# A change to a kernel

A Trainium2 kernel in raw Bass. Each change is traced through the code before it is run; then its result is given, and at the end why.

## The inputs

From the reference program:

~~~python
D_MODEL = 1024
BATCH = 1
SEQ = 256
DEPTH = 2
DEC_BATCH = 8
DEC_SEQ = 1
PAST_LEN = 2048
PAGE_SIZE = 128
MIX_DIM = 2 * D_MODEL
RWKV_DIM = MIX_DIM // 2
RWKV_HEAD = 64
RWKV_HEADS = RWKV_DIM // RWKV_HEAD
DECAY_LORA = 64
AAA_LORA = 64
GATE_LORA = 160
RWKV_PROJ = 3 * RWKV_DIM + DECAY_LORA + AAA_LORA + GATE_LORA
RWKV_GN_EPS = 64e-5
SC_DIM = MIX_DIM // 4
SC_WIDTH = 3
SC_PROJ = 3 * SC_DIM
SSM_DIM = MIX_DIM // 4
SSM_HEADDIM = 64
SSM_HEADS = SSM_DIM // SSM_HEADDIM
SSM_GROUPS = 2
SSM_STATE = 128
SSM_CONV = 4
SSM_CONV_DIM = SSM_DIM + 2 * SSM_GROUPS * SSM_STATE
SSM_PROJ = SSM_DIM + SSM_CONV_DIM + SSM_HEADS
SSD_CHUNK = 128
IN_COLS = RWKV_PROJ + SC_PROJ + SSM_PROJ
D_FF = 2816
NORM_EPS = 1e-6
kernel_name = 'hymba_rwkv7_shortconv_mamba2_macaron_step'
~~~

The reference program's inputs, by name, type and shape:

~~~text
x_prompt: float32 [1, 256, 1024]
x_sample: float32 [8, 1, 1024]
state_rwkv_shift: float32 [2, 8, 3360]
state_rwkv_wkv: float32 [2, 8, 16, 64, 64]
state_sc_buf: float32 [2, 8, 2, 512]
state_ssm_conv: float32 [2, 8, 3, 1024]
state_ssm: float32 [2, 8, 8, 64, 128]
norm_ffn1: float32 [2, 1024]
ffn1_w_in: float32 [2, 1024, 5632]
ffn1_w_out: float32 [2, 2816, 1024]
norm_mix: float32 [2, 1024]
w_in: float32 [2, 1024, 6440]
rwkv_mu: float32 [2, 3360]
rwkv_w0: float32 [2, 1024]
rwkv_w2: float32 [2, 64, 1024]
rwkv_a0: float32 [2, 1024]
rwkv_a2: float32 [2, 64, 1024]
rwkv_g2: float32 [2, 160, 1024]
rwkv_k_k: float32 [2, 1024]
rwkv_k_a: float32 [2, 1024]
rwkv_r_k: float32 [2, 16, 64]
rwkv_ln_w: float32 [2, 1024]
rwkv_ln_b: float32 [2, 1024]
sc_conv_w: float32 [2, 3, 512]
sc_norm: float32 [2, 512]
ssm_conv_w: float32 [2, 4, 1024]
ssm_conv_b: float32 [2, 1024]
ssm_dt_bias: float32 [2, 8]
ssm_A_log: float32 [2, 8]
ssm_D: float32 [2, 8]
ssm_norm: float32 [2, 512]
w_out: float32 [2, 2048, 1024]
norm_ffn2: float32 [2, 1024]
ffn2_w_in: float32 [2, 1024, 5632]
ffn2_w_out: float32 [2, 2816, 1024]
norm_final: float32 [1024]
~~~

## The kernel

This version passes the check below. Parts that the changes do not touch are left out, as marked.

~~~python
from contextlib import ExitStack
import numpy as np
import concourse.bass as bass
from concourse import mybir
F32 = mybir.dt.float32
F32R = mybir.dt.float32r
ALU = mybir.AluOpType
ACT = mybir.ActivationFunctionType
AX = mybir.AxisListType
P = 128
D = 1024
T = 256
NS = 8
N = T + NS
# ... lines 15 to 19 left out
RT = 8
RWKV_PROJ = 3 * D + 64 + 64 + 160
XT = 27
SC = 512
ST = SC // P
# ... lines 25 to 27 left out
MT = 2 * KT
# ... lines 29 to 37 left out
ROWS_B = (("sc_conv_w", 12), ("sc_norm", 4), ("ssm_conv_w", 32), ("ssm_conv_b", 8), ("ssm_norm", 4))
# ... lines 39 to 63 left out
    at, where = 0, {}
# ... lines 65 to 73 left out
class Part:
    def __init__(self, program):
        self.program = program
        self.slot = next(program, None)
    def go(self, slot):
        while self.slot is not None and self.slot <= slot:
            self.slot = next(self.program, None)
    def finish(self):
        while self.slot is not None:
            self.slot = next(self.program, None)
class Stage:
# ... lines 85 to 92 left out
    def s(self, name):
        if name not in self.named:
            self.named[name] = self.sem(name)
        return self.named[name]
    def sb(self, name, shape, dt=F32):
        return self.ctx.enter_context(self.nc.sbuf_tensor(f"{self.tag}_{name}", shape, dt))
# ... lines 99 to 109 left out
class Stream:
    RING = 4
    def __init__(self, st, kp, pieces, halves, raw_ring=4, on_dve=None, buffers=None):
# ... lines 113 to 125 left out
        for n, h in enumerate(halves):
            self.last[h[0]] = n
        for p, dmas in enumerate(pieces):
# ... lines 129 to 171 left out
class Env:
    def const(self, name):
        at, n = CONST_WHERE[name]
        return self.cst[:, at:at + n]
    def col(self, name, i=0, n=1):
        return self.cols[:, COL[name] + i:COL[name] + i + n]
class Norm:
    def __init__(self, st, env, tag, gain, bank, h_hi, h_lo, rs, sq, rt, x_ready=None):
        self.env, self.gain, self.bank, self.x_ready = env, gain, bank, x_ready
# ... lines 181 to 197 left out
    def dve_fold(self, dve):
        dve.wait_ge(self.squared, 1)
        for i, w in enumerate((4, 2, 1)):
# ... lines 201 to 236 left out
class Ffn:
    def __init__(self, st, env, tag, ws, base, norm, place, bank_free, following=None, side=None, mean_after=1):
        self.env, self.ws, self.base, self.norm, self.bank_free = env, ws, base, norm, bank_free
        self.following, self.side, self.mean_after = following, side, mean_after
        at = 0
        self.buf = {}
        for name, shape, dt in FFN_BUFFERS:
            self.buf[name] = place(f"{tag}_{name}", at, shape, dt)
# ... lines 245 to 249 left out
    def pool(self, pool):
        for n in range(self.base, self.base + FFN_OUT):
            if not self.ws.on_dve[n]:
                self.ws.split_lo(pool, n)
    def act(self, act):
        ws, base, buf = self.ws, self.base, self.buf
# ... lines 256 to 264 left out
        for m in range(FT):
            ws.split_hi(act, base + 2 * m + 4)
            silu(m)
            ws.split_hi(act, base + 2 * m + 5)
# ... lines 269 to 273 left out
        for i, n in enumerate(range(FFN_IN, FFN_OUT)):
            ws.split_hi(act, base + n + 4)
# ... lines 276 to 280 left out
    def dve(self, dve):
        ws, base, buf, env, rs = self.ws, self.base, self.buf, self.env, self.norm.rs
        sg, hid, gn, pr, g_hi, g_lo = (buf[k] for k in ("silu_gate", "inner", "gate_normed", "out_scaled", "hid_hi", "hid_lo"))
        dve.wait_ge(self.norm.inverted, 1)
        def gate(m):
            dve.wait_ge(ws.used, base + 2 * m + 1)
# ... lines 287 to 289 left out
        def hidden(m):
            dve.wait_ge(self.silu_done, m + 1)
            dve.wait_ge(ws.used, base + 2 * m + 2)
# ... lines 293 to 299 left out
        for m in range(FT):
            gate(m)
            hidden(m)
            ws.split_lo(dve, base + 2 * m + 5)
# ... lines 304 to 308 left out
        for mt in range(KT):
            n = base + FFN_IN + 6 * (mt // 2) + 4 + mt % 2
# ... lines 311 to 330 left out
    def pe(self, pe):
        ws, base, env, norm = self.ws, self.base, self.env, self.norm
        g_hi, g_lo = self.buf["hid_hi"], self.buf["hid_lo"]
        for n in range(FFN_IN):
# ... lines 335 to 339 left out
            ws.product(pe, base + n, env.ps[:, n % 4, 0:N], norm.h_hi, norm.h_lo, ready=norm.pe_ready(pe) if n == 0 else None)
# ... lines 341 to 344 left out
        for n in range(FFN_IN, FFN_OUT):
# ... lines 346 to 356 left out
            ws.product(pe, base + n, env.ps[:, mt % 4, 0:N], g_hi[:, k0:k0 + kn], g_lo[:, k0:k0 + kn], start=part == 0, stop=part == 2)
class Vectors:
    def __init__(self, st, env, layer, d, place, at):
        self.env = env
        sem = lambda name: st.sem(f"vec_{name}")
        self.rows = place("vector_rows", at, [P, 2, P])
        self.shift = place("shift_rows", at + 1024, [NS, XT * P])
        self.scb = place("sc_rows", at + 14848, [2 * NS, SC])
        self.conv = place("conv_rows", at + 16896, [3 * NS, D])
# ... lines 366 to 382 left out
        for i, name in enumerate(("ssm_dt_bias", "ssm_A_log", "ssm_D")):
# ... lines 384 to 395 left out
    def pe(self, pe):
        env, ps = self.env, self.env.ps
# ... lines 398 to 404 left out
        for m in range(ST):
# ... lines 406 to 411 left out
    def dve(self, dve):
        env, ps = self.env, self.env.ps
# ... lines 414 to 417 left out
        dve.tensor_copy(env.scb[:], ps[:, 4, 256:320].rearrange("p (m j) -> p m j", m=ST)).then_inc(self.copied, 1)
# ... lines 419 to 421 left out
        dve.tensor_scalar(env.omu[:], env.col("rwkv_mu", 0, XT), -1.0, 1.0, ALU.mult, ALU.add).then_inc(self.derived, 1)
        dve.tensor_scalar(env.oka[:], env.col("rwkv_k_a", 0, RT), -1.0, 1.0, ALU.mult, ALU.add).then_inc(self.derived, 1)
        mu = env.col("rwkv_mu", 0, XT).unsqueeze(2).to_broadcast([P, XT, NS])
# ... lines 425 to 428 left out
def load_stage(nc, env, d):
    with Stage(nc, "load") as st:
# ... lines 431 to 436 left out
        with nc.Block() as block:
# ... lines 438 to 445 left out
            def _(pool):
                for i, v in enumerate((NORM_EPS, GN_EPS, 1.0)):
# ... lines 448 to 467 left out
def final_stage(nc, env, d):
    with Stage(nc, "fin") as st:
        sq, rt, rs = st.sb("fin_sq", [P, KT, N]), st.sb("fin_root", [P, N]), st.sb("fin_rs", [P, N])
        gain = env.gains[:, DEPTH * KT:]
        yp, ys = st.sb("y_rows", [P, 2, D]), st.sb("y_sample_rows", [NS, D])
# ... lines 473 to 475 left out
        ps = env.ps
        with nc.Block() as block:
            @block.sync
            def _(sp):
                sp.wait_ge(copied, KT)
                sp.dma_start(d["y_prompt"][0].rearrange("(a p) f -> p a f", p=P), yp[:]).then_inc(stored, 16)
                sp.dma_start(d["y_sample"].rearrange("b a f -> (b a) f"), ys[:]).then_inc(stored, 16)
# ... lines 483 to 504 left out
            def _(dve):
# ... lines 506 to 511 left out
                for k in range(KT):
# ... lines 513 to 515 left out
                    dve.tensor_copy(ys[:, k * P:(k + 1) * P], ps[0:NS, b + 2, 0:P]).then_inc(copied, 1)
# ... lines 517 to 539 left out
def front_stage(nc, env, mix, layer, d):
    with Stage(nc, f"front{layer}") as st:
        s, ps, at = st.s, env.ps, mix.place
        ident, mean, head = env.const("ident"), env.const("mean"), env.const("head")
        neg = env.const("neg")
        half = (slice(0, HS), slice(HS, P))
        A, B, CB, DB, EB = 3, 4, 5, 6, 7
        wi = d["w_in"][layer].rearrange("(k p) c -> p k c", p=P)
        SC0, Z0 = RWKV_PROJ, RWKV_PROJ + SC_PROJ
        X0 = Z0 + 512
        pieces, halves = ffn_pieces(d["ffn1_w_in"], d["ffn1_w_out"], layer, 0)
        base, ffn_count = len(halves), len(pieces)
        halves, tiles = halves + [(ffn_count, 0, 40, KT)], [("tail", 26)]
        pieces.append([((KT, 0, 32), wi[:, :, RWKV_PROJ - 32:RWKV_PROJ]), ((KT, 32, 8), wi[:, :, IN_COLS - 8:IN_COLS])])
        for kind, c0, first, count in (("xbc", X0, 0, 8), ("rwkv", 24 * P, 24, 2), ("z", Z0, 0, 4), ("x", SC0 + 1024, 0, 4),
                                       ("c", SC0 + 512, 0, 4), ("b", SC0, 0, 4), ("rwkv", 8 * P, 8, 8), ("rwkv", 0, 0, 8),
                                       ("rwkv", 16 * P, 16, 8)):
            for i in range(0, count, 2):
                halves += [(len(pieces), off * P, P, KT) for off in range(2)]
                tiles += [(kind, first + i), (kind, first + i + 1)]
# ... lines 560 to 566 stand in the diff
        cum, one_row = at("cum", 7264, [8, T]), at("one_row", 8320, [8, T])
        ctmp = at("c_gate", 9376, [P, 2, N])
        xbc = at("xbc", 12288, [P, 8, 3 + N])
        z, bg = at("z", 20832, [P, 4, N]), at("b_gate", 25056, [P, 4, N])
        hst = at("sample_state", 29280, [P, 4, NS, P])
        outer = at("outer", 45664, [P, NS, P])
        xa = at("xbc_conv", 49760, [P, 8, N])
# ... lines 574 to 587 stand in the diff
        wa2, g2, g2b = at("w2_a2", 0, [P, D]), at("g2", 4096, [P, D]), at("g2_tail", 8192, [32, D])
        nrm = at("kk_norm", 20736, [P, RT, N])
        fac, rk = at("key_factor", 63104, [P, 2, N]), at("r_k", 65216, [P, 2, N])
        lnb = at("ln_bias", 67328, [P, 1])
        r, k, v = mix.xs[:, 0:8], mix.xs[:, 8:16], mix.xs[:, 16:24]
        h_hi, h_lo = st.sb("h_hi", [P, KT, N], F32R), st.sb("h_lo", [P, KT, N], F32R)
        rs = st.sb("norm_rs", [P, N])
        norm1 = Norm(st, env, "ffn1", lambda k: env.gains[:, layer * KT + k:layer * KT + k + 1], EB, h_hi, h_lo,
                     at("ffn1_rs", 75904, [P, N]), at("ffn1_squares", 23232, [P, KT, N]), at("ffn1_root", 31680, [P, N]))
        vec = Vectors(st, env, layer, d, at, 54912)
        norm2 = Norm(st, env, "mix", lambda k: env.col("norm_mix", k), A, h_hi, h_lo, rs, xa, ctmp[:, 0])
        ffn = Ffn(st, env, "ffn1", ws, 0, norm1, at, None, following=norm2, side=vec, mean_after=2)
        norm2.x_ready = ffn.x_added
        zeroed, evicted, kept, last_in = st.sem("zeroed"), st.sem("evicted"), st.sem("kept"), st.sem("last_in")
        shifted, samples = st.sem("shifted"), st.sem("samples_shifted")
        hs_in = d["state_ssm"][layer].rearrange("b (m h) p n -> m (h p) b n", h=2)
        hs_out = d["s_ssm"][layer].rearrange("b (m h) p n -> m (h p) b n", h=2)
        with nc.Block() as block:
# ... lines 606 to 638 left out
            def _(pool):
# ... lines 640 to 644 left out
                ws.split_lo(pool, base)
                ws.split_lo(pool, base + 2)
# ... lines 647 to 671 left out
                for n in range(H):
                    if n >= 4 and not ws.on_dve[base + n]:
                        ws.split_lo(pool, base + n)
# ... lines 675 to 677 left out
            def _(act):
                def gates(p):
# ... lines 680 to 682 left out
                    act.wait_ge(s("lora_ps"), 3 * p + 1)
                    act.activation(mix.cum[:, p, :, 1:C + 1], ps[:, A, 0:T].rearrange("p (c t) -> p c t", c=NCH),
                                   ACT.Sigmoid, bias=env.col("rwkv_w0", p)).then_inc(s("gate_in"), 1)
                    act.activation(mix.sws[:, p], ps[:, A, T:N], ACT.Sigmoid,
                                   bias=env.col("rwkv_w0", p)).then_inc(s("lora_read"), 1)
                    act.wait_ge(s("lora_ps"), 3 * p + 2)
                    act.activation(mix.nb[:, p], ps[:, DB, 0:N], ACT.Sigmoid,
                                   bias=env.col("rwkv_a0", p)).then_inc(s("lora_read"), 1)
                    act.wait_ge(s("lora_ps"), 3 * p + 3)
                    act.activation(mix.g[:, p], ps[:, EB, 0:N], ACT.Copy).then_inc(s("lora_read"), 1)
                def side(act):
# ... lines 694 to 698 left out
                    for slot in range(2, 12):
                        yield slot
                        if slot < 10:
                            i = slot - 2
                            act.wait_ge(evicted, i + 2)
                            act.activation(xa[:, i, 0:T], xbc[:, i, 0:T], ACT.Copy, scale=env.col("ssm_conv_w", i)).then_inc(s("tap0"), 1)
                        if slot >= 4:
                            i = slot - 4
                            act.wait_ge(s("xconv"), 3 * (i + 1))
                            act.activation(xa[:, i, 0:T], xa[:, i, 0:T], ACT.Silu,
                                           bias=env.col("ssm_conv_b", i)).then_inc(s("xa_done"), 1)
                        if slot == 9:
# ... lines 711 to 727 left out
                    act.wait_ge(samples, 1)
# ... lines 729 to 743 left out
                    for m in range(4):
# ... lines 745 to 749 left out
                        for b in range(NS):
                            act.activation(outer[:, b], ps[:, B + b // 4, (b % 4) * P:(b % 4 + 1) * P], ACT.Copy,
# ... lines 752 to 760 left out
                    act.activation(sq, acc, ACT.Square).then_inc(s("sc_sq"), 1)
                    yield 36
                    act.wait_ge(s("y_gated"), 1)
                    act.wait_ge(s("sc_ms"), 1)
                    act.activation(sq, ym, ACT.Square).then_inc(s("ssm_sq"), 1)
                    yield 37
                    act.wait_ge(s("new_ps"), 1)
                    act.activation(sc_rows[:], ps[0:18, A, :], ACT.Copy).then_inc(s("rows_done"), 1)
                    for a in range(2):
                        act.activation(cv_rows[:, a * 512:(a + 1) * 512], ps[0:27, DB + a, :], ACT.Copy).then_inc(s("rows_done"), 1)
                    for a in range(2):
                        yield 37 + a
                        act.wait_ge(s("kk_done"), a + 1)
                        act.activation(nrm[:, 4 * a:4 * a + 4], mix.kkn[:, 4 * a:4 * a + 4], ACT.Square).then_inc(s("kk_sq"), 1)
                    yield 39
                    act.wait_ge(s("rows_done"), 3)
                    act.dma_start(d["p_sc"][layer, 0], sc_rows[0:2, :]).then_inc(s("rows_stored"), 16)
# ... lines 778 to 786 stand in the diff
                            act.activation(nrm[:], nrm[:], ACT.Ln, scale=LN_SCALE).then_inc(s("norm_ln"), 1)
                            act.activation(sc_root[:], sc_root[:], ACT.Ln).then_inc(s("norm_ln"), 1)
                            act.activation(root[:], root[:], ACT.Ln).then_inc(s("norm_ln"), 1)
                            act.wait_ge(s("norm_ln"), 3)
                            act.activation(nrm[:], nrm[:], ACT.Exp, scale=-0.5, bias=lnb[:, 0:1]).then_inc(s("norm_inv"), 1)
# ... lines 792 to 802 stand in the diff
                ws.split_hi(act, 0)
                ws.split_hi(act, 1)
                norm1.act_square(act)
                ws.split_hi(act, 2)
                ws.split_hi(act, 3)
                norm1.act_root(act)
                ffn.act(act)
                norm2.act_square(act)
                norm2.act_root(act)
                act.wait_ge(zeroed, 6)
                more = Part(side(act))
                for n, (kind, m) in enumerate(tiles):
                    more.go(n)
                    ws.split_hi(act, base + n + 4)
                    if kind in ("rwkv", "tail"):
                        q, w = order.index(m), P if kind == "rwkv" else 32
# ... lines 819 to 824 left out
            def _(dve):
                def shift(m):
                    q, w = order.index(m), P if m < XT - 1 else 32
                    dve.wait_ge(kept, q + 1)
                    dve.scalar_tensor_tensor(out=mix.xs[0:w, m, 0:T], in0=prev[0:w, q % 2, 0:T],
                                             scalar=env.col("rwkv_mu", m)[0:w], in1=mix.xs[0:w, m, 0:T],
                                             op0=ALU.mult, op1=ALU.add).then_inc(shifted, 1)
                def shift_samples(m, count):
# ... lines 833 to 835 left out
                    dve.tensor_tensor(mix.xs[:, m:m + count, T:N], mix.xs[:, m:m + count, T:N], env.shift[:, m:m + count],
                                      ALU.add).then_inc(samples, 1)
                def evict(n, kind, m):
                    bank = ps[:, n % 3, 0:N]
                    dve.wait_ge(ws.used, base + n + 1)
# ... lines 841 to 866 left out
                def sample_out(m):
                    dve.wait_ge(s("smp_c"), 2 * m + 2)
                    dve.tensor_reduce(ym[:, m, T:N], outer[:], AX.X, ALU.add).then_inc(s("smp_sum"), 1)
                    dve.wait_ge(s("smp_sum"), m + 1)
                    dve.scalar_tensor_tensor(out=ym[:, m, T:N], in0=xa[:, m, T:N], scalar=env.dcol[:, m:m + 1],
                                             in1=ym[:, m, T:N], op0=ALU.mult, op1=ALU.add).then_inc(s("smp"), 1)
                def side(dve):
# ... lines 874 to 880 left out
                    for i in range(8):
# ... lines 882 to 884 left out
                        done = conv_prompt(dve, s("xconv"), xa[:, i, 0:T], xbc[:, i], lambda j: env.col("ssm_conv_w", 8 * j + i),
# ... lines 886 to 897 left out
                    n = conv_sample(dve, s("smp_conv"), xa[:, :, T:N], outer[:, 0, 0:8 * NS].rearrange("p (m b) -> p m b", b=NS),
                                    [cv[:, :, :, j] for j in range(3)] + [xbc[:, :, 3 + T:3 + N]],
                                    lambda j: env.col("ssm_conv_w", 8 * j, 8))
                    dve.wait_ge(s("smp_conv"), n)
                    dve.tensor_tensor(xa[:, :, T:N], xa[:, :, T:N], env.col("ssm_conv_b", 0, 8).unsqueeze(2).to_broadcast([P, 8, NS]),
# ... lines 903 to 906 left out
                    for c in range(2):
                        dve.tensor_tensor(xdt[:, c], ps[:, B + c, :].rearrange("p (h e) -> p h e", h=8),
# ... lines 909 to 935 left out
                    for m in range(4):
                        dve.scalar_tensor_tensor(out=ym[:, m, 0:T], in0=xa[:, m, 0:T], scalar=env.dcol[:, m:m + 1],
                                                 in1=ps[:, B + m // 2, (m % 2) * T:(m % 2) * T + T], op0=ALU.mult,
# ... lines 939 to 945 left out
                    for i in range(4):
# ... lines 947 to 951 left out
                        dve.wait_ge(s("u_done"), ST)
                        done = conv_prompt(dve, s("uconv"), acc[:, i, 0:T], u[:, i], lambda j: env.col("sc_conv_w", 4 * j + i), 3, done)
                    for m in range(4):
# ... lines 955 to 958 left out
                        if m == 0:
                            scb = env.scb[:].rearrange("p m (b j) -> p m b j", j=2)
                            n = conv_sample(dve, s("smp_sc"), acc[:, :, T:N], scn[:, :, 0:NS], [scb[:, :, :, 0], scb[:, :, :, 1], u[:, :, 2 + T:2 + N]],
                                            lambda j: env.col("sc_conv_w", 4 * j, 4))
                        if m == 1:
# ... lines 964 to 966 left out
                            dve.tensor_tensor(acc, acc, bg[:], ALU.mult).then_inc(s("sc_gated"), 1)
# ... lines 968 to 978 left out
                    dve.tensor_scalar(sc_root[:], ps[:, EB, 0:N], D / SC, NORM_EPS, ALU.mult, ALU.add).then_inc(s("sc_read"), 1)
# ... lines 980 to 982 left out
                    dve.tensor_tensor(ym, ym, z[:], ALU.mult).then_inc(s("y_gated"), 1)
                    for a in range(2):
                        yield 36 + a
                        dve.wait_ge(s("y_gated"), 1)
                        dve.wait_ge(samples, 2)
                        c = slice(4 * a, 4 * a + 4)
                        dve.tensor_tensor(mix.kkn[:, c], k[:, c], env.col("rwkv_k_k", 4 * a, 4).unsqueeze(2).to_broadcast([P, 4, N]),
                                          ALU.mult).then_inc(s("kk_done"), 1)
                    yield 38
                    for g in range(2):
                        dve.wait_ge(s("ssm_ms"), g + 1)
                        dve.tensor_scalar(root[:, g], ps[:, B + g, 0:N], D / 256, NORM_EPS, ALU.mult, ALU.add).then_inc(s("ssm_read"), 1)
                    def cumulate(p):
                        if p == 0:
                            dve.wait_ge(s("rows_stored"), 64)
                        dve.wait_ge(s("lora_read"), 3 * (p + 1))
                        dve.wait_ge(s("gate_in"), p + 1)
                        dve.tensor_tensor_scan(mix.cum[:, p].rearrange("p c t -> p (c t)"), env.const("scan"),
                                               mix.cum[:, p].rearrange("p c t -> p (c t)"), 0.0, ALU.mult,
                                               ALU.add).then_inc(s("cum_sum"), 1)
                        if p >= 2:
                            dve.wait_ge(s("k_done"), p - 1)
                        dve.tensor_scalar(fac[:, p % 2], mix.nb[:, p], env.col("rwkv_k_a", p), env.oka[:, p:p + 1],
                                          ALU.mult, ALU.add).then_inc(s("fac_done"), 1)
                        dve.wait_ge(s("fac_done"), p + 1)
                        dve.tensor_tensor(k[:, p], k[:, p], fac[:, p % 2], ALU.mult).then_inc(s("k_done"), 1)
                    def weigh_bonus(p):
                        if p >= 2:
                            dve.wait_ge(s("bonus_ps"), p - 1)
                        dve.wait_ge(s("k_done"), p + 1)
                        if p == 0:
                            dve.wait_ge(samples, 3)
                        dve.scalar_tensor_tensor(out=rk[:, p % 2], in0=r[:, p], scalar=env.col("rwkv_r_k", p), in1=k[:, p],
                                                 op0=ALU.mult, op1=ALU.mult).then_inc(s("rk_done"), 1)
                    def normed_keys(a):
                        c = slice(4 * a, 4 * a + 4)
                        dve.wait_ge(s("norm_inv"), 1)
                        dve.tensor_tensor(mix.kkn[:, c], mix.kkn[:, c], nrm[:, c], ALU.mult).then_inc(s("kkn_done"), 1)
                    def minus_b(a):
                        c = slice(4 * a, 4 * a + 4)
                        dve.wait_ge(s("fac_done"), c.stop)
                        dve.wait_ge(s("kkn_done"), a + 1)
                        dve.scalar_tensor_tensor(out=mix.nb[:, c], in0=mix.kkn[:, c], scalar=-1.0, in1=mix.nb[:, c], op0=ALU.mult,
                                                 op1=ALU.mult).then_inc(s("nb_done"), 1)
                    for slot in range(40, 52):
                        yield slot
                        if slot < 44:
# ... lines 1030 to 1063 stand in the diff
                norm1.dve_fold(dve)
                ws.split_lo(dve, 1)
                ws.split_lo(dve, 3)
                norm1.dve_invert(dve)
                ffn.dve(dve)
                norm2.dve_fold(dve)
                norm2.dve_invert(dve)
                dve.wait_ge(norm2.inverted, 1)
                dve.wait_ge(zeroed, 6)
                dve.wait_ge(vec.derived, 4)
                more = Part(side(dve))
                for n, (kind, m) in enumerate(tiles + [("end", 0)]):
                    if n < H:
                        evict(n, kind, m)
                    if n and tiles[n - 1][0] in ("rwkv", "tail"):
                        before = tiles[n - 1][1]
# ... lines 1080 to 1084 left out
                    if n + 3 < H and ws.on_dve[base + n + 3]:
                        ws.split_lo(dve, base + n + 3)
# ... lines 1087 to 1089 left out
            def _(pe):
# ... lines 1091 to 1096 left out
                def side(pe):
# ... lines 1098 to 1104 left out
                    for c in range(2):
                        for m in range(4):
                            mm = pe.transpose(ps[:, B + c, m * P:(m + 1) * P], xa[:, m, c * P:(c + 1) * P], ident)
# ... lines 1108 to 1119 left out
                    for j in range(5):
# ... lines 1121 to 1133 left out
                        for h in (2 * j - 2, 2 * j - 1):
# ... lines 1135 to 1139 left out
                            y = ps[half[h % 2], B + h // 4, (h // 2 % 2) * T:(h // 2 % 2) * T + T]
# ... lines 1141 to 1150 left out
                    for g in range(2):
# ... lines 1152 to 1157 left out
                        for h in range(2):
                            mm = row_broadcast(B + h, g, 0, h)
# ... lines 1160 to 1178 left out
                    for i in range(ST):
                        mm = pe.matmul(ps[:, EB, 0:N], mean, sq[:, i], start=i == 0, stop=i == ST - 1)
                    mm.then_inc(s("sc_ms"), 1)
                    yield 36
                    pe.wait_ge(s("new_in"), 7)
                    pe.wait_ge(s("smp_c"), 8)
                    pe.wait_ge(s("sc_read"), 1)
                    for i in range(ST):
                        pe.transpose(ps[0:18, A, i * P:(i + 1) * P], scn[:, i], ident)
                    for i in range(8):
                        mm = pe.transpose(ps[0:27, DB + i // 4, (i % 4) * P:(i % 4 + 1) * P], cvn[:, i], ident)
                    mm.then_inc(s("new_ps"), 1)
                    yield 37
                    pe.wait_ge(s("ssm_sq"), 1)
                    pe.wait_ge(s("outer_in"), 4 * NS)
                    for g in range(2):
                        for i in range(2):
                            mm = pe.matmul(ps[:, B + g, 0:N], mean, sq[:, 2 * g + i], start=i == 0, stop=i == 1)
# ... lines 1197 to 1204 stand in the diff
                                pe.wait_ge(s("lr_done"), 3)
                            else:
                                pe.wait_ge(s("lora_read"), 3 * p)
                            pe.matmul(ps[:, A, 0:N], wa2[0:64, c], mix.xs[0:64, 24], start=True, stop=True).then_inc(s("lora_ps"), 1)
                            pe.matmul(ps[:, DB, 0:N], wa2[64:P, c], mix.xs[64:P, 24], start=True, stop=True).then_inc(s("lora_ps"), 1)
                            pe.matmul(ps[:, EB, 0:N], g2[:, c], mix.xs[:, 25], start=True, stop=False)
                            pe.matmul(ps[:, EB, 0:N], g2b[:, c], mix.xs[0:32, 26], start=False, stop=True).then_inc(s("lora_ps"), 1)
                        if slot < 43:
                            for p in (2 * slot - 78, 2 * slot - 77):
                                pe.wait_ge(s("kk_sq"), p // 4 + 1)
                                if p == 0:
                                    pe.wait_ge(s("ssm_read"), 2)
# ... lines 1217 to 1224 stand in the diff
                            if p >= 2:
                                pe.wait_ge(s("bonus_done"), p - 1)
                            pe.matmul(ps[:, B + p % 2, 0:N], head, rk[:, p % 2], start=True, stop=True).then_inc(s("bonus_ps"), 1)
                ffn.pe(pe)
                more = Part(side(pe))
                for n in range(H):
                    if n >= 3:
                        pe.wait_ge(evicted, n - 2)
                    else:
                        pe.wait_ge(ffn.x_added, n + 5)
                    if n == 3:
                        pe.wait_ge(s("dt_in"), 1)
                    ws.product(pe, base + n, ps[0:halves[base + n][2], n % 3, 0:N], h_hi, h_lo,
                               ready=norm2.pe_ready(pe) if n == 0 else None)
                    if n == 1:
# ... lines 1240 to 1244 left out
def mix_stages(nc, env, layer, d):
    mix = Mix()
    with ExitStack() as ctx:
        aligned = lambda a: (a + 31) // 32 * 32
        xs_at = aligned(nc.sbuf_base)
        mix.xs = ctx.enter_context(nc.sbuf_tensor(f"xs_{layer}", [P, XT, N], F32))
        ys_at = aligned(nc.sbuf_base)
        mix.ys = ctx.enter_context(nc.sbuf_tensor(f"y_short_{layer}", [P, MT - RT, N], F32))
        def rounded(name, address, first):
            return nc.alloc_sbuf_tensor_at(f"{name}_{layer}", [P, RT, N], F32R, offset=address + 4 * N * first)
        mix.short_hi, mix.short_lo = rounded("short_hi", xs_at, 8), rounded("short_lo", ys_at, 0)
        mix.y_hi, mix.y_lo = rounded("y_hi", xs_at, 16), rounded("y_lo", xs_at, 0)
        with ExitStack() as zone:
            base = aligned(nc.sbuf_base)
            zone.enter_context(nc.sbuf_tensor(f"zone_{layer}", [P, ZONE // 4], F32))
            def place(name, offset, shape, dt=F32):
                return nc.alloc_sbuf_tensor_at(f"{name}_{layer}", shape, dt, offset=base + offset)
            mix.place = place
            mix.kkn = place("kk_normed", 12288, [P, RT, N])
            mix.cum = place("cum_decay", 29184, [P, RT, NCH, C + 1])
            mix.sws = place("decay_gate_sample", 37504, [P, RT, NS])
            mix.nb = place("minus_b", 37760, [P, RT, N])
            mix.g = place("gate", 46208, [P, RT, N])
            mix.bonus = place("bonus", 54656, [P, RT, N])
# ... lines 1269 to 1274 stand in the diff
    LV, V = len(LEVELS), 5
    KK, DEC, MB, KEY, REC = range(V)
    with Stage(nc, f"back{layer}") as st:
        s, ps, at = st.s, env.ps, mix.place
        base2 = (nc.sbuf_base + 31) // 32 * 32
        def over(name, offset, shape, dt=F32):
            return nc.alloc_sbuf_tensor_at(f"{name}_{layer}", shape, dt, offset=base2 + offset)
        pq = st.sb("decays", [P, 2, 2, NCH, C + 1])
        ar = st.sb("a_r", [P, 4, 2, T])
        bk = st.sb("b_k", [P, 2, 2, T])
        cend = st.sb("chunk_decay", [P, RT, NCH])
        tok = st.sb("tok", [P, 3, 3, 2, P])
        gm = st.sb("products", [P, 3, 4, 4, C])
        lev = st.sb("n_levels", [P, 2, 4, C])
        x = st.sb("inverse", [P, 2, 4, C])
        xt = st.sb("inverse_t", [P, 3, 4, C])
        t1 = st.sb("n_x", [P, 4, C])
        rw = st.sb("gv_a", [P, 2, 4, 2, C])
        uw = st.sb("u_w", [P, 4, 2, C])
        carry = st.sb("carry", [P, NCH, C])
# ... lines 1295 to 1300 stand in the diff
            return mix.bk0 if p == 0 else bk[:, p % 2]
        def a_r(p):
            return mix.ar0 if p == 0 else ar[:, p % 4]
        rows = st.sb("sample_rows", [P, V, NS, HS])
        prod, outer = st.sb("prod", [P, NS, HS]), st.sb("outer", [P, 2, NS, HS])
        sav = st.sb("sample_sa", [P, NS])
        state, fin = st.sb("sample_wkv", [P, 2, NS, HS]), st.sb("final_state", [C, 2, P])
        r, k, v = mix.xs[:, 0:8], mix.xs[:, 8:16], mix.xs[:, 16:24]
        ident, cau, eye2 = env.const("ident"), env.const("cau2"), env.const("eye2")
        first, levels = env.const("first"), env.const("levels")
        half = (slice(0, C), slice(C, P))
        sin = d["state_rwkv_wkv"][layer].rearrange("b (m h) i j -> m (h i) b j", h=2)
        sout = d["s_wkv"][layer].rearrange("b (m h) i j -> m (h i) b j", h=2)
        fout = d["p_wkv"][layer, 0].rearrange("(m h) i j -> m i h j", h=2)
        STEPS = 8
# ... lines 1316 to 1332 left out
        ws = Stream(st, KT, pieces, halves, raw_ring=3, buffers=(
            [at(f"out_raw{i}", o, [P, KT, 2 * P]) for i, o in enumerate((12288, 37760, 29184))],
            [at(f"out_hi{i}", o, [P, KT, P], F32R) for i, o in enumerate((0, 4096, 8192, 20736))],
            [at(f"out_lo{i}", o, [P, KT, P], F32R) for i, o in enumerate((24832, 63104, 67200, 71296))]))
# ... lines 1337 to 1339 left out
        norm3 = Norm(st, env, "ffn2", lambda k: env.col("norm_ffn2", k), 7, over("ffn2_h_hi", 54912, [P, KT, N], F32R),
# ... lines 1341 to 1345 left out
        with nc.Block() as block:
# ... lines 1347 to 1381 left out
            def _(pool):
# ... lines 1383 to 1409 left out
                def short_split_lo(q):
                    pool.wait_ge(s("short_hi"), q + 1)
                    c = slice(2 * q, 2 * q + 2)
                    pool.tensor_tensor(short_lo[:, c], mix.ys[:, c], short_hi[:, c].bitcast(F32), ALU.subtract).then_inc(s("short_lo"), 1)
# ... lines 1414 to 1447 left out
            def _(act):
                def decays(p):
                    if p >= 3:
                        act.wait_ge(s("weighed"), 4 * (p - 2))
                    for i, sign in enumerate((-DECAY, DECAY)):
# ... lines 1453 to 1478 left out
                    act.wait_ge(s("st_ps"), n + 1)
                    act.activation(state_at[:, c], ps[:, EB + c % 2, G0 + c // 2 * C:G0 + c // 2 * C + C], ACT.Copy,
                                   scale=cend[:, p, c:c + 1]).then_inc(s("st_in"), 1)
                def y_copy(p):
                    act.wait_ge(s("y_ps"), p + 1)
                    act.activation(r[:, p, 0:T].rearrange("p (c o t) -> p c o t", c=2, o=2),
                                   ps[:, EB:EB + 2, Y0:Y0 + P].rearrange("p o (c t) -> p c o t", c=2), ACT.Copy).then_inc(s("y_in"), 1)
                def final_copy(p):
                    act.wait_ge(s("fin_ps"), p + 1)
                    if p >= 2:
                        act.wait_ge(s(f"fin{p % 2}_stored"), 16 * (p // 2))
                    act.activation(fin[:, p % 2], ps[0:C, EB, 0:P], ACT.Copy).then_inc(s("fin_in"), 1)
                    act.wait_ge(s("fin_in"), p + 1)
                    act.dma_start(fout[p], fin[:, p % 2].rearrange("i (h j) -> i h j", h=2)).then_inc(s(f"fin{p % 2}_stored"), 16)
                def short_split_hi(q):
# ... lines 1494 to 1499 stand in the diff
                    if p == 0:
                        act.wait_ge(s("key_row_used"), 1)
                    act.activation(v[:, p], dev[:, p], ACT.Square).then_inc(s("dev_sq"), 1)
                def variance(p):
                    act.wait_ge(s("var_ps"), p + 1)
                    act.activation(v[:, p], ps[:, WB, 0:N], ACT.Copy).then_inc(s("var_in"), 1)
                def inverse_roots(first_pair, end, batch):
                    c = slice(first_pair, end)
                    act.wait_ge(s("var_ln"), batch)
                    act.activation(rstd[:, c], v[:, c], ACT.Exp, scale=-0.5).then_inc(s("rstd"), 1)
                def y_split_hi(p):
                    act.wait_ge(s("y_out"), p + 1)
                    act.activation(y_hi[:, p], r[:, p], ACT.Copy).then_inc(s("y_hi"), 1)
                def shift_rows(i):
                    w = min(4, XT - 4 * i) * P
# ... lines 1515 to 1518 left out
                def shift_store(i):
                    c = slice(512 * i, min(512 * i + 512, RWKV_PROJ))
# ... lines 1521 to 1638 left out
            def _(dve):
# ... lines 1640 to 1701 left out
                def gated(p):
                    dve.wait_ge(s("dev_done"), p + 1)
                    dve.wait_ge(s("bonus_gated"), p + 1)
                    dve.scalar_tensor_tensor(out=mix.g[:, p], in0=dev[:, p], scalar=env.col("rwkv_ln_w", p), in1=mix.g[:, p],
                                             op0=ALU.mult, op1=ALU.mult).then_inc(s("dev_gated"), 1)
                def normed(p):
# ... lines 1708 to 1712 left out
                    dve.tensor_tensor(r[:, p], mix.g[:, p], mix.bonus[:, p], ALU.add).then_inc(s("y_out"), 1)
# ... lines 1714 to 1716 left out
                for g in range(RT + 2):
# ... lines 1718 to 1729 left out
                        update(l, 1)
                        step(l, 1)
                        step(l, 2)
                        update(l, 2)
                    if p >= 0:
                        centre(p)
                    if 0 <= l < RT:
                        step(l, 3)
                        step(l, 4)
                        update(l, 3)
                    if p >= 0:
                        gated(p)
                    if g < RT:
                        start(g)
                    if g < 4:
# ... lines 1745 to 1750 stand in the diff
                        step(l, 6)
                        step(l, 7)
                    if g == RT - 1:
                        ws.split_lo(dve, 1)
                    if g == RT:
                        normed(0)
                        normed(1)
                ws.split_lo(dve, 5)
                for p in range(2, EARLY):
                    normed(p)
                y_split_lo(0)
                y_split_lo(1)
                centre(RT - 1)
                gated(RT - 1)
                for p in range(2, EARLY):
# ... lines 1766 to 1787 left out
            def _(pe):
                def turn(p, part):
                    pe.wait_ge(s("masked"), 2 * p + 1 + part)
                    src = [b_k(p)[:, 0], b_k(p)[:, 1]] if part == 0 else [v[:, p], a_r(p)[:, 0]]
                    for i, x0 in enumerate(src):
# ... lines 1793 to 1796 left out
                def gram(p):
# ... lines 1798 to 1800 left out
                    for cp in range(2):
                        for a in range(2):
                            at = (2 * cp + a) * 2 * C
                            for o in range(2):
                                c = slice((2 * cp + o) * C, (2 * cp + o + 1) * C)
# ... lines 1806 to 2048 left out
def trunk(nc, d):
    with ExitStack() as ctx:
        def sb(name, shape, dt=F32):
            return ctx.enter_context(nc.sbuf_tensor(name, shape, dt))
        env = Env()
        env.cst = sb("cst", [P, sum(n for _, n in CONST_WHERE.values())])
        env.x = sb("x", [P, KT, N])
        env.eps = sb("eps", [P, 3])
        env.cols = sb("cols", [P, NCOLS])
        env.omu = sb("one_minus_mu", [P, XT])
        env.oka = sb("one_minus_ka", [P, RT])
        env.shift = sb("shift_state", [P, XT, NS])
        env.scb = sb("sc_state", [P, ST, 2 * NS])
        env.conv = sb("conv_state", [P, 8, 3 * NS])
        env.heads = sb("ssm_heads", [8, 5])
        env.dcol = sb("ssm_d", [P, 4])
        env.gains = sb("gains", [P, (DEPTH + 1) * KT])
        env.ps = ctx.enter_context(nc.psum_tensor("ps", [P, 8, 512], F32))
# ... lines 2067 to 2088 left out
~~~

## The check

Each version is built for the chip and then run in the instruction-level simulator with its race detector on. The run must end, and the outputs must be finite and agree with the reference within bounds. A version can fail by a data race, a semaphore race, a deadlock, NaN or inf, wrong values, a read of memory that it has not written, or a refusal by the build. The simulator fills memory that was never written with NaN and refuses most reads of bytes that still belong to an earlier tile.

## Change 1, to the kernel above

~~~diff
--- before.py
+++ after.py
@@ -560,7 +560,8 @@
                 pieces.append([((KT, 0, 2 * P), wi[:, :, c0 + i * P:c0 + (i + 2) * P])])
         H = len(tiles)
         ws = Stream(st, KT, pieces, halves, raw_ring=3, on_dve={0, *range(1, len(halves), 2),
-                                                                    *range(base + 4, base + 14, 2), *range(base + 48, base + H, 2)})
+                                                                    *range(base + 4, base + 14, 2), *range(base + 26, base + 39, 2),
+                                                                    *range(base + 48, base + H, 2)})
         order = [m for kind, m in tiles if kind in ("rwkv", "tail")]
         xdt = at("xdt", 0, [P, 2, 8, HS])
         dt, dv, da = at("dt", 4096, [8, N]), at("dt_abs", 5152, [8, N]), at("dt_a", 6208, [8, N])
@@ -574,14 +575,13 @@
         u = at("gated", 58208, [P, ST, 2 + N])
         seg, score = at("segments", 62464, [P, 2, 384]), at("scores", 65536, [P, 2, 384])
         sc_rows, cv_rows = at("sc_new_rows", 62464, [18, SC]), at("conv_new_rows", 64512, [27, D])
-        root = at("root", 68608, [P, 2, N])
         btok = at("b_tok", 70720, [P, 2, 2, P])
         tok = at("tok_cum_dt", 72768, [P, 4, 8])
         lastc, dend = at("cum_last", 72896, [P, 8]), at("decay_end", 72928, [P, 2, 8])
         das = at("dt_sample", 72992, [8, 2 * NS])
         spread, xs_dt = at("spread", 73056, [P, 4, 2 * NS]), at("sample_xdt", 73312, [P, 4, NS])
         scn, cvn = at("sc_new", 73440, [P, ST, 18]), at("conv_new", 73728, [P, 8, 27])
-        sc_root = at("sc_root", 76640, [P, N])
+        root, sc_root = mix.root, mix.sc_root
         sq, ym, acc, ctap = xa[:, 4:8], mix.ys[:, 4:8], mix.ys[:, 0:4], scn
         last = mix.last
         prev = st.sb("prev", [P, 2, 1 + N])
@@ -778,9 +778,9 @@
                     act.dma_start(d["s_sc"][layer].rearrange("b j f -> (b j) f"), sc_rows[2:18, :]).then_inc(s("rows_stored"), 16)
                     act.dma_start(d["p_conv"][layer, 0], cv_rows[0:3, :]).then_inc(s("rows_stored"), 16)
                     act.dma_start(d["s_conv"][layer].rearrange("b j f -> (b j) f"), cv_rows[3:27, :]).then_inc(s("rows_stored"), 16)
-                    for p in range(RT):
-                        yield 40 + p
-                        if p == 4:
+                    for p, slot in enumerate((40, 41, 42, 43, 44, 45, 48, 49)):
+                        yield slot
+                        if p == 5:
                             act.wait_ge(s("norm_max"), RT)
                             act.wait_ge(s("ssm_read"), 2)
                             act.wait_ge(s("ln_bias"), 1)
@@ -792,11 +792,11 @@
                             act.activation(sc_root[:], sc_root[:], ACT.Exp, scale=-0.5).then_inc(s("norm_inv"), 1)
                             act.activation(root[:], root[:], ACT.Exp, scale=-0.5).then_inc(s("norm_inv"), 1)
                         gates(p)
-                    yield 48
-                    act.wait_ge(s("cum_sum"), RT)
-                    act.wait_ge(s("lora_ps"), 3 * RT)
+                    yield 49
+                    act.wait_ge(s("cum_sum"), 1)
                     for i, sign in enumerate((-DECAY, DECAY)):
                         act.activation(mix.pq0[:, i], mix.cum[:, 0], ACT.Exp, scale=sign).then_inc(s("first_pq"), 1)
+                    act.wait_ge(s("lora_read"), 3 * RT)
                     act.activation(mix.vecs[:, :, 1], mix.sws[:], ACT.Exp, scale=-DECAY).then_inc(s("vecs"), 1)
                 for k1 in range(KT):
                     norm1.act_hi(act, k1)
@@ -1030,34 +1030,25 @@
                             for p in (2 * slot - 80, 2 * slot - 79):
                                 dve.wait_ge(s("norm_ps"), p + 1)
                                 dve.tensor_scalar(nrm[:, p], ps[:, B + p % 2, 0:N], 1e-24, None, ALU.max).then_inc(s("norm_max"), 1)
-                        if slot >= 44:
-                            p = slot - 44
-                            dve.wait_ge(s("bonus_ps"), p + 1)
-                            dve.wait_ge(samples, 4 + p)
-                            dve.tensor_tensor(mix.bonus[:, p], v[:, p], ps[:, B + p % 2, 0:N], ALU.mult).then_inc(s("bonus_done"), 1)
-                        if 41 <= slot < 49:
+                        if slot in (45, 47, 50, 51):
+                            for p in {45: (0, 1), 47: (2, 3), 50: (4, 5), 51: (6, 7)}[slot]:
+                                dve.wait_ge(s("bonus_ps"), p + 1)
+                                dve.wait_ge(samples, 4 + p)
+                                dve.tensor_tensor(mix.bonus[:, p], v[:, p], ps[:, B + p % 2, 0:N], ALU.mult).then_inc(s("bonus_done"), 1)
+                        if 41 <= slot < 46:
                             cumulate(slot - 41)
-                        if slot == 43:
-                            weigh_bonus(0)
-                            weigh_bonus(1)
-                        if 44 <= slot < 50:
-                            weigh_bonus(slot - 42)
-                        if slot == 46:
+                        if slot in (47, 49, 50):
+                            cumulate({47: 5, 49: 6, 50: 7}[slot])
+                        if slot in (43, 45, 48, 50):
+                            for p in {43: (0, 1), 45: (2, 3), 48: (4, 5), 50: (6, 7)}[slot]:
+                                weigh_bonus(p)
+                        if slot == 48:
                             normed_keys(0)
                             minus_b(0)
-                        if slot == 47:
+                        if slot == 49:
                             normed_keys(1)
-                        if slot == 48:
-                            dve.wait_ge(s("norm_inv"), 3)
-                            for i in range(ST):
-                                dve.scalar_tensor_tensor(out=acc[:, i], in0=acc[:, i], scalar=env.col("sc_norm", i), in1=sc_root[:],
-                                                         op0=ALU.mult, op1=ALU.mult).then_inc(s("sc_scaled"), 1)
-                        if slot == 49:
+                        if slot == 50:
                             minus_b(1)
-                        if slot == 50:
-                            for m in range(4):
-                                dve.scalar_tensor_tensor(out=ym[:, m], in0=ym[:, m], scalar=env.col("ssm_norm", m), in1=root[:, m // 2],
-                                                         op0=ALU.mult, op1=ALU.mult).then_inc(s("ssm_scaled"), 1)
                 for k1 in range(KT):
                     norm1.dve_lo(dve, k1)
                 ws.split_lo(dve, 0)
@@ -1197,8 +1188,9 @@
                         mm.then_inc(s("ssm_ms"), 1)
                     for slot in range(39, 51):
                         yield slot
-                        if slot < 47:
-                            p, c = slot - 39, slice((slot - 39) * P, (slot - 38) * P)
+                        if slot < 45 or 47 <= slot < 49:
+                            p = slot - 39 if slot < 45 else slot - 41
+                            c = slice(p * P, (p + 1) * P)
                             if p == 0:
                                 pe.wait_ge(s("rows_done"), 3)
                                 pe.wait_ge(s("lora_in"), 64)
@@ -1217,8 +1209,7 @@
                                 if p >= 2:
                                     pe.wait_ge(s("norm_max"), p - 1)
                                 pe.matmul(ps[:, B + p % 2, 0:N], head, nrm[:, p], start=True, stop=True).then_inc(s("norm_ps"), 1)
-                        else:
-                            p = slot - 43
+                        for p in {44: (0, 1), 46: (2, 3), 49: (4, 5), 50: (6, 7)}.get(slot, ()):
                             pe.wait_ge(s("rk_done"), p + 1)
                             if p == 0:
                                 pe.wait_ge(s("norm_max"), RT)
@@ -1269,6 +1260,7 @@
             mix.last = place("last_rows", 77696, [P, XT, 9])
             mix.pq0, mix.bk0 = place("first_decays", 8192, [P, 2, NCH, C + 1]), place("first_b_k", 70720, [P, 2, T])
             mix.ar0, mix.vecs = place("first_a_r", 74592, [P, 2, T]), place("sample_vecs", 72768, [P, RT, 5, NS])
+            mix.root, mix.sc_root = place("ssm_root", 68608, [P, 2, N]), place("sc_root", 76640, [P, N])
             front_stage(nc, env, mix, layer, d)
             back_stage(nc, env, mix, layer, d)
 def back_stage(nc, env, mix, layer, d):
@@ -1295,6 +1287,7 @@
         read = st.sb("read_out", [P, NCH, C])
         state_at = st.sb("states", [P, NCH, C])
         vecs, last = mix.vecs, mix.last
+        root, sc_root = mix.root, mix.sc_root
         sh_rows = at("shift_new_rows", 0, [9, 4, SC])
         SHIFT_BANK = (5, 6, 7, 6, 7, 6, 7)
         def b_k(p):
@@ -1494,6 +1487,7 @@
                     c = slice(2 * q, 2 * q + 2)
                     if q == 0:
                         act.wait_ge(s("weighed"), 4 * (RT - 1))
+                        act.wait_ge(s("short_scaled"), 2 * ST)
                     act.activation(short_hi[:, c], mix.ys[:, c], ACT.Copy).then_inc(s("short_hi"), 1)
                 def square(p):
                     act.wait_ge(s("dev_done"), p + 1)
@@ -1745,6 +1739,13 @@
                         for m in (2 * g, 2 * g + 1):
                             dve.scalar_tensor_tensor(out=mix.bonus[:, m], in0=mix.bonus[:, m], scalar=env.col("rwkv_ln_b", m),
                                                      in1=mix.g[:, m], op0=ALU.add, op1=ALU.mult).then_inc(s("bonus_gated"), 1)
+                    if g == 0:
+                        for i in range(ST):
+                            dve.scalar_tensor_tensor(out=mix.ys[:, i], in0=mix.ys[:, i], scalar=env.col("sc_norm", i), in1=sc_root[:],
+                                                     op0=ALU.mult, op1=ALU.mult).then_inc(s("short_scaled"), 1)
+                        for m in range(4):
+                            dve.scalar_tensor_tensor(out=mix.ys[:, 4 + m], in0=mix.ys[:, 4 + m], scalar=env.col("ssm_norm", m),
+                                                     in1=root[:, m // 2], op0=ALU.mult, op1=ALU.mult).then_inc(s("short_scaled"), 1)
                     if 0 <= l < RT:
                         step(l, 5)
                         update(l, 4)
~~~

### Trace

1. Hunks in order.
   - `on_dve` gains `range(base + 26, base + 39, 2)`.
   - `root` and `sc_root` move to `mix.root` and `mix.sc_root`.
   - ScalarE gate slots become 40–45, 48, 49. The Ln/Exp batch moves from p 4 to p 5, and the waits before `pq0` and `vecs` change.
   - VectorE slots for bonus, `cumulate`, `weigh_bonus`, `normed_keys` and `minus_b` move. The two scalings of `acc` and `ym` leave.
   - TensorE lora slots become 39–44, 47, 48. Bonus matmuls are paired at 44, 46, 49, 50.
   - `mix_stages` places the two roots at 68608 and 76640.
   - `back_stage` aliases them, adds the wait `short_scaled` 8, and adds the scalings at g 0.

2. Split ownership. H is 1+8+2+4+4+4+4+24 = 51. VectorE runs `if n + 3 < H and ws.on_dve[base + n + 3]`, so tiles 26, 28, …, 38 are split at n = 23, 25, …, 35. GPSIMD skips exactly those through `not ws.on_dve[base + n]`. Would a split wait on something VectorE does later? At n, `evict(n)` has already waited for product n. The high split of tile n+3 is issued by ScalarE at its n-1. Nothing later is needed. `Stream`'s body is left out; tiles were already split by both engines before.

3. Addresses. `root` takes 2·264·4 = 2112 bytes, 68608–70720, and `bk0` starts at 70720. `sc_root` takes 1056 bytes, 76640–77696; `ar0` ends at 74592+2048 = 76640 and `last` starts at 77696. `vecs` ends at 74048. All only touch. The offsets are the old ones, so the front's own overlaps are unchanged. The name `sc_root_{layer}` is now made only once.

4. Lora chain. The printed lines give TensorE p = 0..5 at slots 39–44 and p = 6, 7 at 47, 48; ScalarE p at 40–45, 48, 49. First: p 0 at 39, gates(0) at 40. Middle: p 5 at 44 waits `lora_read` 15 from gates(4) at slot 44, the same offset as between the others. Last: p 6 at 47 waits 18 from gates(5) at 45; p 7 at 48 waits 21 from gates(6) at ScalarE 48, which needs `lora_ps` up to 21 from TensorE 47. Banks 3, 6 and 7 are rewritten only after those reads. No cycle.

5. The batch at p 5. It waits `norm_max` 8, produced on VectorE at slots 40–43 (two each) from `norm_ps` at TensorE 39–42. `normed_keys(0)` at 48 waits `norm_inv` 1 from ScalarE 45. That closes.

6. `cumulate`. p 0–4 at 41–45, p 5 at 47, 6 at 49, 7 at 50. It waits `lora_read` 3(p+1) and `gate_in` p+1: p 5 needs ScalarE 45, p 6 needs 48, p 7 needs 49. All come from earlier slots, and the p order is kept, so `k_done` p-1 is in order too.

7. Bonus chain.
   - Slot 43 sets `rk_done` 2, with `k_done` up to 2 from `cumulate(0)` and `cumulate(1)` at 41 and 42.
   - TensorE 44 writes banks 4 and 5 after `norm_max` 8 and `rk_done` 2.
   - VectorE 45 reads both banks, runs `cumulate(4)`, then `weigh_bonus(2)` and (3) with `bonus_ps` 1 and 2.
   - TensorE 46 needs `rk_done` 4 and `bonus_done` 1, 2, all from VectorE 45. VectorE 47 reads the result.
   - VectorE 48 weighs 4 and 5 with `k_done` 6 from slot 47. TensorE 49 follows.
   - VectorE 50 does bonus 4, 5, then `cumulate(7)`, then weigh 6, 7 with `bonus_ps` 5, 6 and `k_done` 8.
   - TensorE 50 needs `rk_done` 8 and `bonus_done` 6. VectorE 51 ends it.

8. Is TensorE 50 waiting on VectorE 50 a cycle? VectorE 50 follows `evict(50)`, which waits product 50. TensorE's `go` line is left out. The earlier code had p = slot − 43, so TensorE 43 waited `rk_done` 1 from VectorE 43, itself after `evict(43)`. That could only run with the product before the slot's side work, so product 50 precedes TensorE slot 50. No cycle.

9. Samples for v. `bonus` p waits `samples` 4+p. The v tiles are 43–50, shifted at n = 44+p. The new slots are 45, 45, 47, 47, 50, 50, 51, 51, never earlier than 44+p. The shifts are on the same queue before the slot work, the relation the old slot 44+p already needed.

10. `minus_b(1)` at 50 waits `fac_done` 8; `cumulate(7)` is earlier in the same slot. `kkn_done` 2 came at slot 49. `minus_b(0)` at 48 waits 4. Both close.

11. Removed waits before `pq0`. `pq0` spans 8192–10272, over `g2_tail` at 8192, which every lora matmul reads; the removed `lora_ps` 24 guarded it. Does the write now race with the matmuls? ScalarE has just run gates(7), whose last wait is `lora_ps` 3·7+3 = 24, earlier on its in-order queue. Covered. The input `mix.cum[:, 0]` is finished by the first scan, hence `cum_sum` 1. `vecs` reads all of `sws`, written by ScalarE itself; `lora_read` 24 counts all of those writes, which covers the same-engine read.

12. Dropped `cum_sum` 8 before `vecs` at 72768–74048: the old tenants there (including `tok`, `spread`, `scn`, `cvn`) are read before `new_ps` and the slot 36–38 work in the printed lines. ScalarE has since passed `new_ps` and `norm_max` 8. No printed VectorE access at slot 41 or later touches them.

13. Moved scalings. In the front they held `norm_inv` 3, which ordered ScalarE's Exp writes before VectorE's read. Now the read is in the next stage's Block. `kkn` and `bonus` cross that same boundary under per-stage semaphores, so the boundary carries the order. Shapes are [P, 264] on both inputs, all in SBUF, with a [P, 1] scalar: legal. `acc` is `mix.ys[:, 0:4]` and `ym` is `mix.ys[:, 4:8]`, so the slices match. No printed wait names `sc_scaled` or `ssm_scaled`.

14. Readers of `mix.ys` in the back. `short_split_hi(0)` waits `short_scaled` 2·ST = 8, and the increments are 4+4. Later q follow in ScalarE order; GPSIMD waits `short_hi`. `short_lo` overlays `ys`, written only after that. ScalarE already waits `weighed` 28 there, far past g 0, and the scalings carry no wait of their own, so no deadlock appears.

15. Is `root` overwritten in the back before g 0 ends? `out_lo2` spans 67200–71296 and covers it. It holds half 2, whose raw piece 1 lands at 37760, the `nb` buffer, and it also covers `bk0`. `nb` spans all eight pairs, so that load belongs after the late pairs. The guarding lines are left out. `sc_root` is covered by no printed back buffer.

16. Weighing. No printed line shows a fault. The riskiest new access is g 0's read of `root` against `out_lo2`; the raw buffer standing on `nb` places that write late. The other risk, `pq0` over `g2_tail`, is closed by gates(7)'s `lora_ps` 24. The forecast is that the version will pass, with some doubt from the unseen back-stage placements.

Verdict before the run: it passes the check (chance of passing: 82 in 100).

### Result

The version passed the check. It also gave the right result on a Trainium2 chip.

## Why change 1 passed

A near version read memory that it had not written, or went out of bounds:

~~~text
RuntimeError: Attempt to read data for sbuf tensor sc_root_back_0_6040 (id: 119) accessed memory that's potentially conflicting with
  - sc_root_0_186 (line 1253, 
~~~

From that version to this one:

~~~diff
--- before.py
+++ after.py
@@ -576,5 +576,4 @@
         seg, score = at("segments", 62464, [P, 2, 384]), at("scores", 65536, [P, 2, 384])
         sc_rows, cv_rows = at("sc_new_rows", 62464, [18, SC]), at("conv_new_rows", 64512, [27, D])
-        root = at("root", 68608, [P, 2, N])
         btok = at("b_tok", 70720, [P, 2, 2, P])
         tok = at("tok_cum_dt", 72768, [P, 4, 8])
@@ -583,5 +582,5 @@
         spread, xs_dt = at("spread", 73056, [P, 4, 2 * NS]), at("sample_xdt", 73312, [P, 4, NS])
         scn, cvn = at("sc_new", 73440, [P, ST, 18]), at("conv_new", 73728, [P, 8, 27])
-        sc_root = at("sc_root", 76640, [P, N])
+        root, sc_root = mix.root, mix.sc_root
         sq, ym, acc, ctap = xa[:, 4:8], mix.ys[:, 4:8], mix.ys[:, 0:4], scn
         last = mix.last
@@ -1262,4 +1261,5 @@
             mix.pq0, mix.bk0 = place("first_decays", 8192, [P, 2, NCH, C + 1]), place("first_b_k", 70720, [P, 2, T])
             mix.ar0, mix.vecs = place("first_a_r", 74592, [P, 2, T]), place("sample_vecs", 72768, [P, RT, 5, NS])
+            mix.root, mix.sc_root = place("ssm_root", 68608, [P, 2, N]), place("sc_root", 76640, [P, N])
             front_stage(nc, env, mix, layer, d)
             back_stage(nc, env, mix, layer, d)
@@ -1288,5 +1288,5 @@
         state_at = st.sb("states", [P, NCH, C])
         vecs, last = mix.vecs, mix.last
-        root, sc_root = at("ssm_root_back", 68608, [P, 2, N]), at("sc_root_back", 76640, [P, N])
+        root, sc_root = mix.root, mix.sc_root
         sh_rows = at("shift_new_rows", 0, [9, 4, SC])
         SHIFT_BANK = (5, 6, 7, 6, 7, 6, 7)
~~~

The weak place was the scaling moved into `back_stage`. At g 0 VectorE reads `sc_root[:]` and `root[:, m // 2]`, bytes that ScalarE's Exp wrote in `front_stage`. `root, sc_root = mix.root, mix.sc_root`, in both stages, makes writer and reader use one tensor each, placed once in `mix_stages` at 68608 and 76640.

The near version placed `at("sc_root", 76640, [P, N])` in the front and `at("sc_root_back", 76640, [P, N])` in the back: the same 1056 bytes under two names. Its message refuses a read of `sc_root_back_0_6040` because it conflicts with `sc_root_0_186`, the owner that had been written. The rule comes from the check and the message: most reads, under another tensor, of bytes that still belong to an earlier one are refused, even at an equal address. `ssm_root_back` had the same form; its read comes after the `sc_root` reads, and the message does not name it.

Whether the near version would go wrong on a chip was not run. The addresses are equal, so it is likely a checker-only refusal.

The dropped `norm_inv` 3 wait is no loss: the read stands in the next stage's Block. `short_hi` is made from no unscaled `mix.ys`, since `short_split_hi(0)` waits `short_scaled` 8 = 4 + 4.

The trace in hindsight. The forecast was right. Steps 3 and 13 decided it, on addresses, order and shapes; neither says that the back's read must go through the very tensor the front wrote, which is what the near version broke.

Step 15, "it also covers `bk0`": `out_lo2` ends at 67200 + 4096 = 71296, so it covers only 576 of the 2048 bytes of `bk0`. Its "half 2, whose raw piece 1" is a guess, since the back's pieces are left out. Step 11's "which every lora matmul reads" is too wide: of each p's four lora matmuls only the one with `g2b` reads `g2_tail`, and `lora_ps` 24 covers the last of those. Step 8 infers TensorE's order around a left-out `go` line. Step 12 speaks for `tok` and `spread`, whose readers are mostly left out.

The pass settles these three doubts for the simulator; the chip run gave the right result.

To carry over. When a read moves to a later stage of a raw kernel with hand-placed buffers, check that it uses the tensor that the writer used, not a second tensor placed at the same address.
